# A change to a kernel

A Trainium2 kernel in Tile for eight cores. Each change is traced through the code before it is run; then its result is given, and at the end why.

## The inputs

From the reference program:

~~~python
D_MODEL = 1024
BATCH = 1
SEQ = 1024
DEPTH = 2
PLE_DIM = 256
N_EVEN = (DEPTH + 1) // 2
N_ODD = DEPTH // 2
A_WIDTH = D_MODEL // 2
A_GROUPS = 4
A_GROUP_DIM = A_WIDTH // A_GROUPS
A_CHUNK = 128
B_HEADS = 4
B_HEAD_DIM = (D_MODEL // 2) // B_HEADS
B_WIDTH = B_HEADS * B_HEAD_DIM
B_CONV = 4
B_CHUNK = 64
C_HEADS = 8
C_HEAD_DIM = D_MODEL // (2 * C_HEADS)
C_VALUE_DIM = 2 * C_HEAD_DIM
Q_BLOCK = 128
D_FF = 4 * D_MODEL
EVEN_IN = 2 * A_WIDTH + 4 * B_WIDTH + 2 * B_HEADS
NORM_EPS = 1e-6
RES_SCALE = 0.5
kernel_name = 'hybrid_gmlp_gdn_diffattn_trunk'
~~~

The reference program's inputs, by name, type and shape, before any split over the cores:

~~~text
x: bfloat16 [1, 1024, 1024]
p: bfloat16 [2, 1, 1024, 256]
ln_mix_e: bfloat16 [1, 1024]
w_in_e: bfloat16 [1, 1024, 3080]
gmlp_v_gain: bfloat16 [1, 512]
gmlp_ws: bfloat16 [1, 4, 128, 128]
gmlp_bs: bfloat16 [1, 4, 128]
gdn_conv: bfloat16 [1, 4, 1536]
gdn_a_log: bfloat16 [1, 4]
gdn_dt_bias: bfloat16 [1, 4]
gdn_out_gain: bfloat16 [1, 128]
w_out_e: bfloat16 [1, 1024, 1024]
ln_mix_o: bfloat16 [1, 1024]
w_qkv_o: bfloat16 [1, 1024, 3072]
attn_q_gain: bfloat16 [1, 64]
attn_k_gain: bfloat16 [1, 64]
diff_lambda: bfloat16 [1, 4, 64]
attn_sub_gain: bfloat16 [1, 128]
w_out_o: bfloat16 [1, 1024, 1024]
ln_mlp: bfloat16 [2, 1024]
w_mlp1: bfloat16 [2, 1024, 4096]
w_mlp2: bfloat16 [2, 4096, 1024]
ln_ple: bfloat16 [2, 1024]
w_ple_gate: bfloat16 [2, 1024, 1024]
w_ple_proj: bfloat16 [2, 256, 1024]
~~~

## The kernel

This version passes the check below. Parts that the changes do not touch are left out, as marked.

~~~python
import math
import numpy as np
import ml_dtypes
from concourse import mybir
import concourse.bass as bass
from concourse.libnrt import TRN2_NUM_CORES_PER_NODE, PhysicalAddress
from concourse.replica_groups import get_dma_mask_from_physical, logical_to_physical_core_id
bf = mybir.dt.bfloat16
f32 = mybir.dt.float32
AF = mybir.ActivationFunctionType
OP = mybir.AluOpType
AX = mybir.AxisListType
ALL = ("core_a", "core_b", "hbm")
RG = [list(range(8))]
EPS = 1e-6
LAM_INIT = 0.8 - 0.6 * math.exp(-0.3)
DBG = None
def input_shard_spec():
    return {"p": (None, None, ALL, None)}
def _consts():
    j = np.arange(128)[:, None]
    i = np.arange(128)[None, :]
# ... lines 23 to 40 left out
def kernel(tc, ins, outs):
# ... lines 42 to 49 left out
    V, S, G, PE, SY = nc.vector, nc.scalar, nc.gpsimd, nc.tensor, nc.sync
# ... lines 51 to 56 left out
    def T(shape, dt=bf, name=None, bufs=None, pool=None, tag=None):
        cnt[0] += 1
        nm = name or f"t{cnt[0]}"
        return (pool or cur[0]).tile(shape, dt, name=nm, tag=tag or nm, bufs=bufs)
    psum = [None]
    def P(dt=f32, n=512, tag="b"):
        cnt[0] += 1
        return psum[0].tile([128, n], dt, name=f"ps{cnt[0]}", tag=tag, bufs={"f": 2, "d": 4}.get(tag))
    def Pd(dt=f32, n=512):
        return P(dt, n, "d")
    def Pf(dt=f32, n=512):
        return P(dt, n, "f")
    def dbg(name, ap):
        if DBG is not None:
            DBG(tc, name, ap)
# ... lines 72 to 87 left out
    G.dma_start(out=wba[:], in_=w_in[:, :, 3072:3080])
    brow = T([1, 776], bf, "brow")
    G.dma_start(out=brow[:, 512:516], in_=ins["gdn_a_log"][:, :])
    G.dma_start(out=brow[:, 516:520], in_=ins["gdn_dt_bias"][:, :])
# ... lines 92 to 96 left out
    def rowload(ap, n):
        G.dma_start(out=rows2[rl[0]:rl[0] + n, :], in_=ap)
        rl[0] += n
        return rl[0] - n
    def const_loads():
        SY.dma_start(out=cf[:], in_=cf_d[:, :])
        SY.dma_start(out=cb[:, 128:1280], in_=cb_d[:, 128:1280])
    gi_ = {}
    def late_loads():
        G.dma_start(out=wst[:], in_=ins["gmlp_ws"][0].rearrange("g t s -> t g s"))
        G.dma_start(out=brow[:, 0:512], in_=ins["gmlp_v_gain"][:, :])
        G.dma_start(out=brow[:, 520:776], in_=ins["diff_lambda"].rearrange("o a d -> o (a d)"))
        gi_["bs"] = rowload(ins["gmlp_bs"][0], 4)
        gi_["og"] = rowload(ins["gdn_out_gain"][:, :], 1)
        gi_["mlp"] = rowload(ins["ln_mlp"].rearrange("o (k c) -> (o k) c", c=128), 16)
        gi_["ple"] = rowload(ins["ln_ple"].rearrange("o (k c) -> (o k) c", c=128), 16)
        gi_["mixo"] = rowload(ins["ln_mix_o"].rearrange("o (k c) -> (o k) c", c=128), 8)
        gi_["sg"] = rowload(ins["attn_sub_gain"][:, :], 1)
        for nm in ("q", "k"):
            gi_[nm] = rl[0]
            rl[0] += 1
            src = ins[f"attn_{nm}_gain"][:, :]
            for c in range(2):
                G.dma_start(out=rows2[gi_[nm]:gi_[nm] + 1, c * 64:c * 64 + 64], in_=src)
        for l in range(2):
            G.dma_start(out=pm[l][:], in_=ins["p"][l, 0])
    wdma = []
    gate = [None]
    gates = {}
    def after(inst, prev):
        tc.add_manual_dep(inst.ins, prev.ins.name, mybir.DependencyInfo(mybir.DependencyClass.Sync, mybir.DependencyReason.DATA),
                          reason="stream pacing")
    def wload(view, kk=8, n=512):
        t = wp.tile([128, 8, 512], bf, name=f"w{cnt[0]}", tag="w")
# ... lines 131 to 136 left out
        for a in range(2):
            d = SY.dma_start(out=dst[:, a * hk:(a + 1) * hk, :], in_=view[:, a * hk:(a + 1) * hk, :])
            if len(wdma) >= 3:
                after(d, wdma[-3])
            if gate[0] is not None:
                after(d, gate[0])
                gate[0] = None
            if len(wdma) in gates:
                after(d, gates[len(wdma)])
            wdma.append(d)
        return dst
    def cols(w, c):
        return wload(w.rearrange("(k p) n -> p k n", p=128)[:, :, c * 512:(c + 1) * 512])
# ... lines 150 to 165 left out
    psum[0] = es1.enter_context(tc.psum_pool(name="ps", bufs=2))
    def rsq(dst, src, n, eps=EPS, scale=1.0):
        pw(dst, src, n * eps)
    pw_i = [None]
    def pw(dst, src, add):
        pn, fn = dst.shape[0], dst.shape[1]
        cnt[0] += 1
        t = sb.tile([128, 16], f32, name=f"pw{cnt[0]}", tag="pw", bufs=4)
        V.tensor_scalar_add(t[0:pn, 0:fn], src, add)
        pw_i[0] = G.tensor_tensor(out=dst, in0=t[0:pn, 0:fn], in1=mhalf[0:pn, 0:fn], op=OP.pow)
    vgain = T([128, 512], bf, "vgain")
    warm = vgain[:]
    V.memset(warm, 0.0)
    wm_ps = Pf()
    def warmup(n):
        for _ in range(n):
            i_ = PE.matmul(wm_ps[:], lhsT=warm[:, 0:128], rhs=warm, start=True, stop=True)
        return i_
    warmup(5)
    mhalf = T([128, 16], f32, "mhalf")
    V.memset(mhalf[:], -0.5)
    phalf = T([128, 16], f32, "phalf")
    V.memset(phalf[:], 0.5)
# ... lines 189 to 196 left out
    bcs = T([128, 8], f32, "bcs")
    gt = T([128, 48], f32, "gt")
    w_i = warmup(6)
    def lam_const():
        bl_ps = P()
        PE.matmul(bl_ps[:, 0:256], lhsT=ones1[:], rhs=brow[:, 520:776], start=True, stop=True)
        lpr = T([128, 2, 64], f32)
        lpv = bl_ps[:, 0:256].rearrange("p (a b d) -> p a b d", a=2, b=2)
        lpc = T([128, 2, 64], f32)
        V.tensor_copy(lpc[:], lpv[:, :, 0, :])
        V.tensor_mul(lpr[:], lpv[:, :, 1, :], lpc[:])
        lsum = T([128, 2], f32)
        V.tensor_reduce(out=lsum[:], in_=lpr[:], axis=AX.X, op=OP.add)
        lex = T([128, 2], f32)
        S.activation(lex[:], lsum[:], AF.Exp)
        V.tensor_sub(nlam[:], lex[:, 1:2], lex[:, 0:1])
        V.tensor_scalar_add(nlam[:], nlam[:], -LAM_INIT)
# ... lines 214 to 216 left out
    rs = T([128, 1], f32)
    rsq(rs[:], ss[:], 1024)
    xn = T([128, 1024], bf, "xn")
    V.tensor_scalar(out=xn[:], in0=xm[:], scalar1=rs[:], scalar2=32.0, op0=OP.mult, op1=OP.mult)
# ... lines 221 to 223 left out
    rsh = T([3, 1], f32)
    rsq(rsh[:], ssh[:], 1024)
    with tc.issue_after(pw_i[0].ins):
        late_loads()
    V.tensor_mul(rsh[:], rsh[:], hmsk[:])
    xnh = T([3, 1024], bf)
    xnh_i = V.tensor_scalar(out=xnh[:], in0=xh[:], scalar1=rsh[:], scalar2=32.0, op0=OP.mult, op1=OP.mult)
    def transT(dst, src, gain=None, n=8, tg="b", split=True):
# ... lines 232 to 236 left out
        if split:
            for hf in range(2):
                k0 = hf * hn
                v_i = V.tensor_mul(dst[:, k0:k0 + 2], tv[hf][:, 0:2], gain[:, k0:k0 + 2].unsqueeze(2).to_broadcast([128, 2, 128]))
                for k in (k0 + 2, k0 + 3):
                    s_i = S.activation(dst[:, k, :], tv[hf][:, k - k0, :], AF.Copy, scale=gain[:, k:k + 1])
            return v_i, s_i
        v_i = V.tensor_mul(dst[:, 0:hn], tv[0], gain[:, 0:hn].unsqueeze(2).to_broadcast([128, hn, 128]))
        for k in range(hn, n):
            s_i = S.activation(dst[:, k, :], tv[1][:, k - hn, :], AF.Copy, scale=gain[:, k:k + 1])
        return v_i, s_i
    hnT = T([128, 8, 132], bf, "hnT")
    gme = gt1[:, G_mixe:G_mixe + 8]
# ... lines 250 to 258 left out
    def hh(t, h):
        return t[:, h * 128:(h + 1) * 128]
    def h4(t):
        return t[:].rearrange("p (h t) -> p h t", h=4)
# ... lines 263 to 265 left out
    cvp = {}
    def behind(*ins):
        st_ = ExitStack()
        for i_ in ins:
            if i_ is not None:
                st_.enter_context(tc.issue_after(i_.ins))
        return st_
    def diags(c, va, sa, lead=0):
        for b4 in range(4):
            blk = c * 4 + b4
            for j in range(4):
                tap = gt1[:, j * 12 + blk:j * 12 + blk + 1]
                if j == 3 and sa is not None:
                    with behind(sa):
                        S.activation(dg[:, j * 12 + blk, :], identb, AF.Copy, scale=tap)
                else:
                    lead -= 1
                    with behind(None if lead >= 0 else va):
                        V.tensor_scalar(out=dg[:, j * 12 + blk, :], in0=identb, scalar1=tap, scalar2=None, op0=OP.mult)
    def conv(c, w, P, va=None, sa=None, whole=True):
        with behind(va, sa):
            for half in range(2):
                pp = P()
# ... lines 289 to 308 left out
            t = T([128, 512], bf, f"silu{c}")
            last[0] = V.scalar_tensor_tensor(out=t[:], in0=th_[:], scalar=1.0, in1=cp[:], op0=OP.add, op1=OP.mult)
        return t
    last = [None]
    def hT(src, nm, eng, P):
        tp = P(bf, 1024)
        for h in range(4):
            PE.transpose(hh(tp, h), hh(src, h), identb)
        t = T([128, 512], bf, nm)
        if eng is S:
            S.copy(t[:], tp[:, 0:512])
        else:
            last[0] = V.tensor_copy(t[:], tp[:, 0:512])
        return t
# ... lines 323 to 330 left out
    KT = T([128, 512], bf, "KT")
# ... lines 332 to 334 left out
    for h in range(2):
        S.activation(jks[:], hh(K2, 2 + h), AF.Square, accum_out=n2[:, 2 + h:3 + h])
        n2_i = V.tensor_tensor_reduce(out=jk[:], in0=hh(K2, h), in1=hh(K2, h), scale=1.0, scalar=0.0, op0=OP.mult, op1=OP.add,
                               accum_out=n2[:, h:h + 1])
    kt_ps = [P(bf, 1024, "d"), P(bf, 1024, "d")]
# ... lines 340 to 353 left out
    sp = T([128, 4], f32)
    V.scalar_tensor_tensor(out=sp[:], in0=al[:], scalar=0.0, in1=ln[:], op0=OP.max, op1=OP.add)
    g = T([128, 4], f32)
    V.scalar_tensor_tensor(out=g[:], in0=sp[:], scalar=-1.0, in1=nea[:], op0=OP.mult, op1=OP.mult)
    be = T([128, 4], f32)
# ... lines 359 to 373 left out
    for h in range(4):
        with behind(k2_i):
            V.scalar_tensor_tensor(out=hh(dd, h), in0=hh(gr_ps, h), scalar=gc[:, h:h + 1], in1=dmask,
                                   op0=OP.subtract, op1=OP.add)
    Et = T([128, 512], bf, "Et")
    S.activation(Et[:], dd[:], AF.Exp)
# ... lines 380 to 387 left out
    ci = T([128, 4], f32, "ci")
    V.tensor_scalar_add(ci[:], n2[:, 0:4], 4 * EPS)
    V.reciprocal(ci[:], ci[:])
    V.tensor_mul(ci[:], ci[:], beta[:])
# ... lines 392 to 395 left out
    v0 = T([128, 4], f32)
    V.tensor_scalar(out=v0[:], in0=n2[:, 0:4], scalar1=4 * EPS, scalar2=0.25, op0=OP.add, op1=OP.mult)
    G.tensor_tensor(out=vs[:], in0=v0[:], in1=phalf[:, 0:4], op=OP.pow)
    At = T([128, 512], bf, "At")
    idb2 = identb.unsqueeze(1).to_broadcast([128, 2, 128])
    def g2(t, gi):
        return t[:, gi * 256:(gi + 1) * 256]
    def mask2(eng, l, gi):
        return eng.tensor_mul(g2(Ct[l], gi).rearrange("p (h t) -> p h t", h=2), g2(At, gi).rearrange("p (h t) -> p h t", h=2),
                       lvm[l].unsqueeze(1).to_broadcast([128, 2, 128]))
    Ct = [T([128, 512], bf, f"Ct{l}") for l in range(7)]
    X, XT = [None, None], [None, None]
# ... lines 408 to 428 left out
    for l in range(1, 7):
        fill[l] = (xt_i, x_i)
        Y = [None, None]
        for gi in range(2):
            y_ps = Pd()
            for h in range(2):
                with behind(last_mm if h == 0 else None):
                    y_mm = PE.matmul(hh(y_ps, h), lhsT=hh(g2(Ct[l], gi), h), rhs=hh(X[gi], h), start=True, stop=True)
            last_mm = y_mm
            Y[gi] = T([128, 256], bf, f"Y{gi}", bufs=2)
            x_i = S.activation(Y[gi][:], y_ps[:, 0:256], AF.Copy, scale=-1.0)
        for gi in range(2):
            if l < 6:
                z_ps = Pd()
                for h in range(2):
                    with behind(last_mm if h == 0 else None):
                        PE.matmul(hh(z_ps, h), lhsT=hh(XT[gi], h), rhs=hh(Y[gi], h), start=True, stop=True)
                nX = T([128, 256], bf, f"X{gi}", bufs=2)
# ... lines 447 to 449 left out
            for h in range(2):
                with behind(last_mm if h == 0 else None):
                    zt_mm = PE.matmul(hh(zt_ps, h), lhsT=hh(Y[gi], h), rhs=hh(XT[gi], h), start=True, stop=True)
            last_mm = zt_mm
# ... lines 454 to 456 left out
    def xt(h):
        return hh(XT[h // 2], h % 2)
    diags(2, hn_v, None)
    V2 = conv(2, wv, Pf, n2_i, kt_i)
    def hscale(src, sc, nm, beh, eng=V):
        t = T([128, 512], bf, nm)
        for h in range(4):
            with behind(beh):
                eng.tensor_scalar(out=hh(t, h), in0=hh(src, h), scalar1=sc[:, h:h + 1], scalar2=None, op0=OP.mult)
        return t
    kbe = T([128, 4], f32)
    kd = T([128, 4], f32)
    with behind(fill[1][0]):
        V.tensor_scalar_mul(kbe[:], egc[:], -1.0)
        V.tensor_mul(kd[:], ci[:], edf[:])
    Kbe = hscale(K2, kbe, "Kbe", fill[2][0])
    glI = T([128, 4, 128], bf, "glI")
    for h in range(4):
        with behind(ct_g):
            G.tensor_scalar(out=glI[:, h, :], in0=identb, scalar1=egl[:, h:h + 1], scalar2=None, op0=OP.mult)
    Vb = hscale(V2, vs, "Vb", ct_g, G)
# ... lines 478 to 480 left out
    def a2a(dst, src):
        with tc.collective(replica_groups=RG, shared_outs=[dst], sems=1) as cc:
            (recv,) = cc.sems
            inc = cc.remote_dma_broadcast_einops(dst, src, remote_sem=recv, rearrange="R p S f -> S p R f")
            return cc.wait_inc(recv, inc, acquire=[dst])
    def pmm(ps, lhs, w, ks):
        for k in ks:
            PE.matmul(ps[:], lhsT=lhs[:, k, :], rhs=w[:, k, :], start=(k == 0), stop=(k == 7))
# ... lines 489 to 512 left out
    U = T([128, 512], bf, "U")
    V.tensor_copy(U[:], u_ps[:])
    cp = Pf()
    def conv_q(b4):
        for j in range(4):
            PE.matmul(hh(cp, b4), lhsT=pT[:, b4, j:j + 128], rhs=dg[:, j * 12 + b4, :], start=(j == 0), stop=(j == 3))
    conv_q(0)
    conv_q(1)
    snd = T([128, 8, 192], bf, "snd")
    sv = snd[:].rearrange("p (h a) c -> p h a c", a=2)
    m_ps, b_ps = P(), Pd()
    for h in range(4):
        PE.matmul(hh(m_ps, h), lhsT=identb, rhs=glI[:, h, :], start=True, stop=False)
        PE.matmul(hh(m_ps, h), lhsT=hh(Wn, h), rhs=hh(Kd, h), start=False, stop=True)
    S.copy(sv[:, :, 0, 0:128], h4(m_ps))
    for h in range(4):
        PE.matmul(hh(b_ps, h), lhsT=hh(Kd, h), rhs=hh(U, h), start=True, stop=True)
    V.tensor_copy(sv[:, :, 1, 0:128], sv[:, :, 0, 0:128])
    V.tensor_copy(snd[:, :, 128:192], b_ps[:].rearrange("p (s c) -> p s c", c=64))
    rcv = T([128, 8, 192], bf, "rcv")
    a2a(rcv[:], snd[:])
    conv_q(2)
    conv_q(3)
    th_ = T([128, 512], bf, "tanh", bufs=2)
    S.activation(th_[:], cp[:], AF.Tanh, scale=0.5)
    Q2 = T([128, 512], bf, "silu0")
    V.scalar_tensor_tensor(out=Q2[:], in0=th_[:], scalar=1.0, in1=cp[:], op0=OP.add, op1=OP.mult)
    vps = P()
    pmm(vps, hv, wu[1], range(8))
    Qd = T([128, 512], bf, "Qd")
    for h in range(4):
        V.tensor_scalar(out=hh(Qd, h), in0=hh(Q2, h), scalar1=egc[:, h:h + 1], scalar2=None, op0=OP.mult)
    gl_i = S.activation(vg[:], vps[:], AF.Gelu_apprx_tanh)
    qt_ps = Pd(bf, 1024)
    for h in range(4):
        PE.transpose(hh(qt_ps, h), hh(Q2, h), identb)
    QT = T([128, 512], bf, "QT")
    qt_i = V.tensor_copy(QT[:], qt_ps[:, 0:512])
    ups, zps = Pf(), Pf()
    pmm(ups, hv, wu[0], (0, 1))
    res = T([128, 8, 64], bf, "res")
    V.memset(res[:, 0, :], 0.0)
    e2 = T([128, 4], f32)
    V.memset(e2[:], 0.0)
    QKt = T([128, 512], bf, "QKt")
    qk_ps = Pd()
    V.tensor_copy(res[:, 1, :], rcv[:, 0, 128:192])
    for r in range(1, 7):
        s_ps = Pd()
        prev = rcv[:, 0, 128:192] if r == 1 else res[:, r, :]
        PE.matmul(s_ps[:, 0:64], lhsT=rcv[:, r, 0:128], rhs=prev, start=True, stop=True)
        if r == 1:
            for h in range(4):
                PE.matmul(hh(qk_ps, h), lhsT=hh(KT, h), rhs=hh(QT, h), start=True, stop=True)
        else:
            pmm(ups, hv, wu[0], (r,))
        V.tensor_add(res[:, r + 1, :], s_ps[:, 0:64], rcv[:, r, 128:192])
        if r < 5:
            h = r - 1
            V.scalar_tensor_tensor(out=hh(QKt, h), in0=hh(qk_ps, h), scalar=ci[:, h:h + 1], in1=hh(Et, h), op0=OP.mult, op1=OP.mult)
    S0 = T([128, 8, 64], bf, "S0")
    a2a(S0[:], res[:])
    pmm(ups, hv, wu[0], (7,))
    S.activation(ug[:], ups[:], AF.Gelu_apprx_tanh)
    pt_ps = Pd()
    for h in range(4):
        PE.matmul(hh(pt_ps, h), lhsT=hh(Qd, h), rhs=identb, start=True, stop=False)
        PE.matmul(hh(pt_ps, h), lhsT=hh(Wn, h), rhs=hh(QKt, h), start=False, stop=True)
    Pt = T([128, 512], bf, "Pt")
    pt_i = S.copy(Pt[:], pt_ps[:])
    st = T([128, 4, 6], f32)
    mvv = T([128, 4, 2], f32)
    for q in range(4):
        V.bn_stats(st[:, q, :], vg[:, q * 128:(q + 1) * 128])
        V.bn_aggr(mvv[:, q, :], st[:, q, :])
    rv = T([128, 4], f32)
    pw(rv[:], mvv[:, :, 1], EPS)
    bc_ps = P()
    PE.matmul(bc_ps[:], lhsT=ones1[:], rhs=brow[:, 0:512], start=True, stop=True)
    S.copy(vgain[:], bc_ps[:])
    gt2_ps = P(bf, 1024)
    PE.transpose(gt2_ps[:, 0:48], rows2[:, :], identb[0:48, 0:48])
    V.tensor_copy(gt[:], gt2_ps[:, 0:48])
    wsp = Pd(bf, 1024)
    for q in range(4):
        PE.transpose(hh(wsp, q), wst[:, q, :], identb)
    wsT = T([128, 4, 128], bf)
    V.tensor_mul(wsT[:], wsp[:, 0:512].rearrange("p (g t) -> p g t", g=4), inclb.unsqueeze(1).to_broadcast([128, 4, 128]))
    pmm(zps, hv, wz, range(8))
    S.activation(zt[:], zps[:], AF.Tanh, scale=0.5)
    vn = T([128, 512], bf)
    for h in range(4):
        V.tensor_tensor_reduce(out=jk[:], in0=hh(Q2, h), in1=hh(Q2, h), scale=1.0, scalar=0.0, op0=OP.mult, op1=OP.add,
                               accum_out=n2[:, 4 + h:5 + h])
    for q in range(4):
        V.tensor_scalar(out=hh(vn, q), in0=hh(vg, q), scalar1=mvv[:, q, 0:1], scalar2=rv[:, q:q + 1], op0=OP.subtract, op1=OP.mult)
    V.tensor_mul(vn[:], vn[:], vgain[:])
    V.tensor_scalar(out=e2[:], in0=n2[:, 4:8], scalar1=EPS * 128 * 128, scalar2=4 * EPS * EPS * 128 * 128, op0=OP.mult, op1=OP.add)
    V.scalar_tensor_tensor(out=zs[:], in0=zt[:], scalar=1.0, in1=zps[:], op0=OP.add, op1=OP.mult)
    S0f = S0[:].rearrange("p (h a) c -> p h (a c)", a=2)
    o_ps = [Pd(), Pd()]
    def oh(h):
        return hh(o_ps[h // 2], h % 2)
    for h in range(4):
        PE.matmul(oh(h), lhsT=hh(QKt, h), rhs=hh(U, h), start=True, stop=False)
        PE.matmul(oh(h), lhsT=hh(Pt, h), rhs=S0f[:, h, :], start=False, stop=True)
    sps = P()
    for q in range(4):
        PE.matmul(hh(sps, q), lhsT=wsT[:, q, :], rhs=hh(vn, q), start=True, stop=True)
    cat = T([128, 1024], bf, "cat")
    so = T([128, 4], f32)
    og = T([128, 512], bf)
    ro = T([128, 4], f32)
    jk3 = T([128, 128], bf)
    for h in range(4):
        S.activation(jk3[:], oh(h), AF.Square, accum_out=so[:, h:h + 1])
    pproj(0, None)
    for p in (1, 0):
        c2 = slice(2 * p, 2 * p + 2)
        V.tensor_mul(og[:, p * 256:p * 256 + 256], o_ps[p][:, 0:256], zs[:, p * 256:p * 256 + 256])
    for p in (0, 1):
        c2 = slice(2 * p, 2 * p + 2)
        V.tensor_add(so[:, c2], so[:, c2], e2[:, c2])
        G.tensor_tensor(out=ro[:, c2], in0=so[:, c2], in1=mhalf[:, c2], op=OP.pow)
    for q in range(4):
        V.scalar_tensor_tensor(out=hh(cat, q), in0=hh(sps, q), scalar=gt[:, gi_['bs'] + q:gi_['bs'] + q + 1], in1=hh(ug, q),
                               op0=OP.add, op1=OP.mult)
    catT = T([128, 8, 128], bf, "catT", pool=sb)
    tpc = Pf(bf, 1024)
    for k in range(4):
        PE.transpose(hh(tpc, k), hh(cat, k), identb)
    S.copy(catT[:, 0:4, :], tpc[:, 0:512].rearrange("p (k t) -> p k t", t=128))
    tpg = Pf(bf, 1024)
    for h in range(4):
        V.tensor_scalar(out=cat[:, 512 + h * 128:640 + h * 128], in0=hh(og, h), scalar1=ro[:, h:h + 1],
                        scalar2=math.sqrt(128.0), op0=OP.mult, op1=OP.mult)
        PE.transpose(hh(tpg, h), cat[:, 512 + h * 128:640 + h * 128], identb)
    V.tensor_scalar(out=catT[:, 4:8, :], in0=tpg[:, 0:512].rearrange("p (k t) -> p k t", t=128),
                    scalar1=gt[:, gi_['og']:gi_['og'] + 1], scalar2=0.5, op0=OP.mult, op1=OP.mult)
    manual.__exit__(None, None, None)
    gdn_es.close()
    cur[0] = es.enter_context(tc.sbuf_pool(name="late", bufs=1, reuse_waits="tile"))
    def outproj(lhs, ws, resid, l):
        h = T([128, 1024], f32, f"h_{l}", tag="h", bufs=2)
        hb = T([128, 1024], bf, "hb", bufs=2)
        for n in range(2):
            ps = P()
            pmm(ps, lhs, ws[n], range(8))
            sl_ = slice(n * 512, (n + 1) * 512)
            V.tensor_add(hb[:, sl_], ps[:], resid[:, sl_])
            rest.append(lambda ps=ps, sl_=sl_: V.tensor_add(h[:, sl_], ps[:], resid[:, sl_]))
            if n == 0:
                rest.pop()()
        return h, hb
    def sumsq(h, nm, after_i):
        s_ = T([128, 1], f32, nm)
        with behind(after_i):
            S.activation(junk[:], h[:], AF.Square, accum_out=s_[:])
        return s_
    rest = []
    def turn(hb, gain, nm):
        hT_ = T([128, 8, 128], bf, "hT", bufs=2)
        v_i, s_i = transT(hT_[:], hb, gain)
        with behind(v_i):
            while rest:
                rest.pop(0)()
        return hT_, sumsq(hb, nm, s_i)
    early = []
    def turn_half(hT_, hb, gain, hf, mm):
        if hT_ is None:
            hT_ = T([128, 8, 128], bf, "hT", bufs=2)
        tp = P(bf, 1024)
        k0 = hf * 4
        with behind(mm):
            for k in range(4):
                t_i = PE.transpose(hh(tp, k), hb[:, (k0 + k) * 128:(k0 + k + 1) * 128], identb)
        nv = 4 if hf else 2
        v_i = V.tensor_mul(hT_[:, k0:k0 + nv], tp[:, 0:nv * 128].rearrange("p (k t) -> p k t", t=128),
                           gain[:, k0:k0 + nv].unsqueeze(2).to_broadcast([128, nv, 128]))
        s_i = None
        for k in range(nv, 4):
            s_i = S.activation(hT_[:, k0 + k, :], hh(tp, k), AF.Copy, scale=gain[:, k0 + k:k0 + k + 1])
        with behind(v_i):
            while rest:
                rest.pop(0)()
        s_ = T([128, 1], f32, "ssh", bufs=4)
        with behind(s_i):
            S.activation(junk[:, hf * 512:hf * 512 + 512], hb[:, hf * 512:hf * 512 + 512], AF.Square, accum_out=s_[:])
        return hT_, s_, t_i
    def mlp(h, hb, l):
        hT_, s_ = turn(hb, gt[:, gi_['mlp'] + 8 * l:gi_['mlp'] + 8 * l + 8], f"ssm{l}")
        r2 = T([128, 1], f32, f"r2{l}")
        V.tensor_scalar(out=r2[:], in0=s_[:], scalar1=1.0 / 1024, scalar2=EPS, op0=OP.mult, op1=OP.add)
        V.reciprocal(r2[:], r2[:])
        aT = T([128, 32, 128], bf, "aT")
        for c in range(8):
            if l == 0 and c == 0:
                for z in range(2):
                    gates[len(wdma) + 2 + z] = qt_i
                    gates[len(wdma) + 4 + z] = pt_i
            if l == 1 and c == 0:
                for z in range(2):
                    gates[len(wdma) + 10 + z] = otr_i
            w = cols(ins["w_mlp1"][l], c)
            ps = P()
            for f in range(4):
                for k in range(8):
                    PE.matmul(ps[:, f * 128:(f + 1) * 128], lhsT=w[:, k, f * 128:(f + 1) * 128], rhs=hT_[:, k, :],
                              start=(k == 0), stop=(k == 7))
            rl_ = T([128, 512], bf, "rl", bufs=2)
            S.activation(rl_[:], ps[:], AF.Relu)
            V.tensor_mul(aT[:, c * 4:(c + 1) * 4, :].rearrange("p k t -> p (k t)"), rl_[:], rl_[:])
        h2 = T([128, 1024], f32, f"h2_{l}", tag="h", bufs=2)
        h2b = T([128, 1024], bf, "hb", bufs=2)
        r_h = h
        w2 = ins["w_mlp2"][l].rearrange("(c k p) n -> p c k n", p=128, k=8)
        for n in range(2):
            ps = P()
            sl_ = slice(n * 512, (n + 1) * 512)
            for c in range(4):
                w = wload(w2[:, c, :, sl_])
                if n == 1 and c == 3:
                    early.append(turn_half(None, h2b, gt[:, gi_['ple'] + 8 * l:gi_['ple'] + 8 * l + 8], 0, None))
                for k in range(8):
                    PE.matmul(ps[:], lhsT=aT[:, c * 8 + k, :], rhs=w[:, k, :], start=(c + k == 0), stop=(c * 8 + k == 31))
            V.scalar_tensor_tensor(out=h2b[:, sl_], in0=ps[:], scalar=r2[:], in1=h[:, sl_], op0=OP.mult, op1=OP.add)
            rest.append(lambda ps=ps, sl_=sl_: V.scalar_tensor_tensor(out=h2[:, sl_], in0=ps[:], scalar=r2[:], in1=r_h[:, sl_],
                                                                      op0=OP.mult, op1=OP.add))
            if n == 0:
                rest.pop()()
        return h2, h2b
    every = []
    def ple(h, hb, l, last_=False):
        ws = [cols(ins["w_ple_gate"][l], n) for n in range(2)]
        if last_:
            for n in range(2):
                e_ = wp.tile([128, 8, 512], bf, name=f"every{n}", tag="w")
                G.memset(e_[:], 0.0)
                every.append(e_)
        hT_, s0, _ = early.pop()
        pss = [P(), P()]
        def gate_mm(n, ks, mm):
            for k in ks:
                with behind(mm):
                    mm = PE.matmul(pss[n][:], lhsT=hT_[:, k, :], rhs=ws[n][:, k, :], start=(k == 0), stop=(k == 7))
            return mm
        mm = gate_mm(0, range(4), None)
        _, s1_, mm = turn_half(hT_, hb, gt[:, gi_['ple'] + 8 * l:gi_['ple'] + 8 * l + 8], 1, mm)
        mm = gate_mm(1, range(4), mm)
        mm = gate_mm(0, range(4, 8), mm)
        mm = gate_mm(1, range(4, 8), mm)
        V.tensor_add(s0[:], s0[:], s1_[:])
        r = T([128, 1], f32, f"rp{l}")
        rsq(r[:], s0[:], 1024)
        V.tensor_scalar_mul(r[:], r[:], 16.0)
        h3 = T([128, 1024], f32, f"h3_{l}", tag="h", bufs=2)
        h3b = T([128, 1024], bf, "hb", bufs=2)
        r_h = h
        prev = None
        for n in range(2):
            ps = pss[n]
            sl_ = slice(n * 512, (n + 1) * 512)
            tg = T([128, 512], bf, "tg", bufs=2)
            S.activation(tg[:], ps[:], AF.Tanh, scale=r[:])
            tm = T([128, 512], f32, "sq", bufs=2)
            with behind(prev):
                V.scalar_tensor_tensor(out=tm[:], in0=tg[:], scalar=1.0, in1=pp_sb[l][:, sl_], op0=OP.add, op1=OP.mult)
            prev = V.tensor_add(h3b[:, sl_], tm[:], h[:, sl_])
            if not last_:
                rest.append(lambda tm=tm, sl_=sl_: V.tensor_add(h3[:, sl_], tm[:], r_h[:, sl_]))
        return h3, h3b
    es1.close()
    es1 = ExitStack()
    psum[0] = es1.enter_context(tc.psum_pool(name="psB", bufs=8))
    h, hb = outproj(catT, wo, xm, 0)
    h, hb = mlp(h, hb, 0)
    dbg("h2", h)
    h, hb = ple(h, hb, 0)
    dbg("h3", h)
    wpp.append(wload(ins["w_ple_proj"][1].rearrange("(k p) n -> p k n", p=128), 2, 1024))
    qk0 = T([128, 8, 256], bf, "qk0")
    qk1 = T([128, 8, 256], bf, "qk1")
    vr = T([128, 8, 128], bf, "vr")
    for t_, z0, z1 in ((qk0, 64, 128), (qk1, 0, 64)):
        G.memset(t_[z0:z1], 0.0)
        G.memset(t_[z0:z0 + 2, :, 0:128], 1.0)
        SY.dma_start(out=t_[z0:z0 + 2, :, 128:256], in_=sl_d[bass.ds(pid, 1), :, :].rearrange("o a (b t) -> (o a) b t", t=128))
    hT1, s1 = turn(hb, gt[:, gi_['mixo']:gi_['mixo'] + 8], "ss1")
    r1 = T([128, 1], f32)
    rsq(r1[:], s1[:], 1024)
    V.tensor_scalar_mul(r1[:], r1[:], 32.0)
    epr = T([128, 1], f32)
    V.tensor_scalar(out=epr[:], in0=s1[:], scalar1=EPS / 1024, scalar2=EPS * EPS, op0=OP.mult, op1=OP.add)
    gq = T([128, 1], f32)
    V.tensor_scalar_mul(gq[:], gt[:, gi_['q']:gi_['q'] + 1], 64 ** -0.5)
    qsnd = T([128, 8, 384], bf, "qsnd")
    def qk_proj(c, last_mm):
        w = cols(ins["w_qkv_o"][0], c)
        ps = P()
        for k in range(8):
            with behind(last_mm):
                last_mm = PE.matmul(ps[:], lhsT=hT1[:, k, :], rhs=w[:, k, :], start=(k == 0), stop=(k == 7))
        return ps, last_mm
    def qk_stat(ps):
        sq = T([128, 512], f32, "sq", bufs=2)
        S.activation(sq[:], ps[:], AF.Square)
        n8 = T([128, 8], f32, "n8", bufs=2)
        V.tensor_reduce(out=n8[:], in_=sq[:].rearrange("p (s d) -> p s d", d=64), axis=AX.X, op=OP.add)
        m8 = T([128, 8], f32, "m8", bufs=2)
        last[0] = V.tensor_scalar(out=m8[:], in0=n8[:], scalar1=1.0 / 64, scalar2=epr[:], op0=OP.mult, op1=OP.add)
        G.tensor_tensor(out=m8[:], in0=m8[:], in1=mhalf[:, 0:8], op=OP.pow)
        return m8
    def qk_apply(ps, m8, after_i):
        qn = T([128, 512], bf, "qn", bufs=3)
        with behind(after_i):
            V.tensor_mul(qn[:].rearrange("p (s d) -> p s d", d=64), ps[:].rearrange("p (s d) -> p s d", d=64),
                         m8[:].unsqueeze(2).to_broadcast([128, 8, 64]))
        return qn
    def qk_out(c, qn, last_mm):
        tp = P(bf, 1024)
        for b in range(4):
            with behind(last_mm):
                last_mm = PE.transpose(hh(tp, b), hh(qn, b), identb)
        off = 0 if c < 2 else 128
        h0 = (c % 2) * 4
        gg = gq[:] if c < 2 else gt[:, gi_['k']:gi_['k'] + 1]
        S.activation(qsnd[:, h0:h0 + 4, off:off + 128], tp[:, 0:512].rearrange("p (h t) -> p h t", h=4), AF.Copy, scale=gg)
        return last_mm
    last_mm, stat, pend = None, None, []
    for c in (2, 3, 0, 1, 4, 5):
        ps, last_mm = qk_proj(c, last_mm)
        if c < 4:
            now = (c, ps, qk_stat(ps))
            if stat:
                pend.append((stat[0], qk_apply(*stat[1:], last[0])))
            stat = now
        else:
            if stat:
                pend.append((stat[0], qk_apply(*stat[1:], None)))
                stat = None
            V.tensor_scalar(out=qsnd[:, (c - 4) * 4:(c - 4) * 4 + 4, 256:384], in0=ps[:].rearrange("p (h t) -> p h t", h=4),
                            scalar1=r1[:], scalar2=None, op0=OP.mult)
        if c in (0, 1, 4):
            last_mm = qk_out(*pend.pop(0), last_mm)
    last_mm = qk_out(*pend.pop(0), last_mm)
    pproj(1, None)
    lam_const()
    wps = P()
    with behind(last_mm):
        for _ in range(6):
            PE.matmul(wps[:], lhsT=hT1[:, 0, :], rhs=hT1[:, 0:4, :].rearrange("p k t -> p (k t)"), start=True, stop=True)
    with tc.collective(replica_groups=RG, shared_outs=[qk0[0:64], qk1[64:128], vr[:]], sems=3) as cc:
        parts = [(qk0[0:64], qsnd[0:64, :, 0:256]), (qk1[64:128], qsnd[64:128, :, 0:256]), (vr[:], qsnd[:, :, 256:384])]
        inc = [cc.remote_dma_broadcast_einops(dst, src, remote_sem=sem, rearrange="R p S f -> S p R f")
               for (dst, src), sem in zip(parts, cc.sems)]
        for (dst, _), sem, n in zip(parts, cc.sems, inc):
            cc.wait_inc(sem, n, acquire=[dst])
    es1.close()
    es2 = ExitStack()
    ps2 = es2.enter_context(tc.psum_pool(name="ps2", bufs=3))
    ps3 = es2.enter_context(tc.psum_pool(name="ps3", bufs=2))
    osnd = T([128, 8, 128], bf, "osnd")
    first_s = [None]
    qk = [qk0, qk1]
    def sbank(nm):
        return ps2.tile([128, 1024], f32, name=nm, tag="s")
    class Blocks:
        def __init__(self, ids):
            self.ids = ids
            self.n = len(ids)
            self.big = ids[0] >= 4
            self.end = ids[0] in (2, 3)
            nm_ = "_".join(map(str, ids))
            self.name = nm_
            self.nm = [T([128, 2], f32, f"nm{i}") for i in ids]
            self.l = [T([128, 2], f32, f"l{i}") for i in ids]
            self.ss = T([128, self.n], f32, f"ss{nm_}")
            self.ls = T([128, self.n], f32, f"ls{nm_}")
            self.r = T([128, self.n], f32, f"r{nm_}")
            self.off, c = [], 0
            for i in ids:
                self.off.append(c)
                c += (i + 1) * 128
            self.p, self.ln = [None, None], []
        def score(self, rs):
            t = sbank(f"sc{self.name}_{rs[0]}")
            self.sc = t
            for r in rs:
                for i, c0 in zip(self.ids, self.off):
                    c0 = c0 + r * 512 if len(rs) == 2 else c0
                    for b0 in range(0, i + 1, 4):
                        nb = min(4, i + 1 - b0)
                        end = b0 + nb == i + 1
                        mm = PE.matmul(t[:, c0 + b0 * 128:c0 + (b0 + nb) * 128].rearrange("p (b t) -> p b t", t=128),
                                       lhsT=qk[r][:, i, 0:128], rhs=qk[r][:, b0:b0 + nb, 128:256], start=True, stop=not end)
                        if first_s[0] is None:
                            first_s[0] = mm
                        if end:
                            PE.matmul(t[:, c0 + i * 128:c0 + i * 128 + 128], lhsT=identb, rhs=qmask, start=False, stop=True)
            for x, (i, c0) in enumerate(zip(self.ids, self.off)):
                w_ = (i + 1) * 128
                if len(rs) == 2:
                    V.tensor_reduce(out=self.nm[x][:], in_=t[:].rearrange("p (r c) -> p r c", r=2)[:, :, c0:c0 + w_],
                                    axis=AX.X, op=OP.max, negate=True)
                else:
                    V.tensor_reduce(out=self.nm[x][:, rs[0]:rs[0] + 1], in_=t[:, 0:w_], axis=AX.X, op=OP.max, negate=True)
        def exp(self, rs):
            if len(rs) == 2:
                q_ = T([128, 1024], bf, "pq", bufs=2)
                self.p = [q_[:, 0:512], q_[:, 512:1024]]
            else:
                self.p[rs[0]] = T([128, 1024], bf, "p_", bufs=4)[:]
            for r in rs:
                for x, (i, c0) in enumerate(zip(self.ids, self.off)):
                    w_ = (i + 1) * 128
                    s0 = c0 + r * 512 if len(rs) == 2 else c0
                    S.activation(self.p[r][:, c0:c0 + w_], self.sc[:, s0:s0 + w_], AF.Exp, bias=self.nm[x][:, r:r + 1],
                                 accum_out=self.l[x][:, r:r + 1])
                    if r == 0:
                        ln_ = T([128, 1], f32, "ln_", bufs=4)
                        G.tensor_mul(ln_[:], self.l[x][:, 0:1], nlam[:])
                        self.ln.append(ln_)
        def ratio(self):
            self.d = []
            for x in range(self.n):
                ra = T([128, 1], f32, "ra", bufs=4)
                V.reciprocal(ra[:], self.l[x][:, 1:2])
                d_ = T([128, 128], bf, "d_", bufs=4)
                V.tensor_scalar(out=d_[:], in0=identb, scalar1=ra[:], scalar2=self.ln[x][:], op0=OP.mult, op1=OP.mult)
                self.d.append(d_)
                G.tensor_mul(self.ls[:, x:x + 1], self.l[x][:, 0:1], self.l[x][:, 0:1])
            self.at = T([128, 1024], bf, "at", bufs=2)
            if self.end:
                self.t = sbank(f"ao{self.name}")
        def mix(self, part):
            blk = [(x, b) for x, i in enumerate(self.ids) for b in range(i + 1)][part * 4:part * 4 + 4]
            self.a = self.t[:, 0:512] if self.end else ps3.tile([128, 512], f32, name=f"ap{self.name}_{part}", tag="a")[:]
            if part == 0:
                for _ in range(2):
                    PE.matmul(self.a, lhsT=identb, rhs=cb[:, 0:512], start=True, stop=True)
            for y, (x, b) in enumerate(blk):
                js = slice(self.off[x] + b * 128, self.off[x] + (b + 1) * 128)
                PE.matmul(hh(self.a, y), lhsT=self.p[0][:, js], rhs=identb, start=True, stop=False)
                PE.matmul(hh(self.a, y), lhsT=self.p[1][:, js], rhs=self.d[x][:], start=False, stop=True)
            self.w = len(blk) * 128
        def evac(self, part, eng):
            dst, src = self.at[:, part * 512:part * 512 + self.w], self.a[:, 0:self.w]
            if eng is S:
                S.copy(dst, src)
            else:
                V.tensor_copy(dst, src)
        def value(self):
            self.o = self.t[:, 512:1024] if self.end else ps3.tile([128, 512], f32, name=f"op{self.name}", tag="a")[:]
            y = 0
            PE.matmul(self.o[:, 256:512], lhsT=identb, rhs=cb[:, 0:256], start=True, stop=True)
            for x, i in enumerate(self.ids):
                for j in range(i + 1):
                    self.vmm = PE.matmul(hh(self.o, x), lhsT=self.at[:, (y + j) * 128:(y + j + 1) * 128], rhs=vr[:, j, :],
                              start=(j == 0), stop=(j == i))
                y += i + 1
                jk2 = T([128, 128], f32, "jk2", bufs=2)
                S.activation(jk2[:], hh(self.o, x), AF.Square, accum_out=self.ss[:, x:x + 1])
            if not self.end:
                oc = T([128, 256], f32, "oc", bufs=2)
                S.copy(oc[:, 0:128 * self.n], self.o[:, 0:128 * self.n])
                self.o = oc
            G.tensor_scalar(out=self.ls[:], in0=self.ls[:], scalar1=128 * EPS, scalar2=None, op0=OP.mult)
            G.tensor_add(self.ss[:], self.ss[:], self.ls[:])
            G.tensor_tensor(out=self.r[:], in0=self.ss[:], in1=mhalf[:, 0:self.n], op=OP.pow)
        def scale(self, eng):
            for x, i in enumerate(self.ids):
                if not self.end:
                    G.tensor_scalar(out=osnd[:, i, :], in0=hh(self.o, x), scalar1=self.r[:, x:x + 1], scalar2=None, op0=OP.mult)
                elif eng is S:
                    S.activation(osnd[:, i, :], hh(self.o, x), AF.Copy, scale=self.r[:, x:x + 1])
                else:
                    V.tensor_scalar(out=osnd[:, i, :], in0=hh(self.o, x), scalar1=self.r[:, x:x + 1], scalar2=None, op0=OP.mult)
    b7, b10, b6, b5, b4, b3, b2 = (Blocks(i_) for i_ in ([7], [1, 0], [6], [5], [4], [3], [2]))
    with ExitStack():
        b7.score([0])
        b7.exp([0])
        b7.score([1])
        b7.exp([1])
        b10.score([0, 1])
        b10.exp([0, 1])
        b6.score([0])
        b7.ratio()
        b6.exp([0])
        b6.score([1])
        b7.mix(0)
        b7.evac(0, S)
        b10.ratio()
        b6.exp([1])
        b5.score([0])
        b7.mix(1)
        b7.evac(1, V)
        b5.exp([0])
        b6.ratio()
        b10.mix(0)
        b10.evac(0, V)
        b5.score([1])
        b7.value()
        b6.mix(0)
        b6.evac(0, S)
        b5.exp([1])
        b7.scale(S)
        b4.score([0])
        b6.mix(1)
        b6.evac(1, V)
        b5.ratio()
        b4.exp([0])
        b10.value()
        b4.score([1])
        b5.mix(0)
        b5.evac(0, S)
        b4.exp([1])
        b10.scale(S)
        b6.value()
        b3.score([0, 1])
        b5.mix(1)
        b5.evac(1, V)
        b4.ratio()
        b3.exp([0, 1])
        b6.scale(S)
        b2.score([0, 1])
        b4.mix(0)
        b4.evac(0, V)
        b5.value()
        b2.exp([0, 1])
        b4.mix(1)
# ... lines 1043 to 1056 left out
    wps = ps3.tile([128, 512], f32, name="wps", tag="a")
    with behind(b2.vmm, b3.vmm):
        for _ in range(10):
            PE.matmul(wps[:], lhsT=identb, rhs=cb[:, 0:512], start=True, stop=True)
# ... lines 1061 to 1067 left out
    for k in range(8):
        otr_i = PE.transpose(tpo[:, k * 128:(k + 1) * 128], orc[:, k, :], identb)
    V.tensor_scalar(out=oT[:], in0=tpo[:].rearrange("p (k t) -> p k t", t=128), scalar1=gt[:, gi_['sg']:gi_['sg'] + 1],
                    scalar2=(1.0 - LAM_INIT) * math.sqrt(128.0), op0=OP.mult, op1=OP.mult)
    for z in range(2):
        gates[len(wdma) + 2 + z] = first_s[0]
    h, hb = outproj(oT, [cols(ins["w_out_o"][0], n) for n in range(2)], h, 1)
    dbg("h4", h)
    h, hb = mlp(h, hb, 1)
    dbg("h5", h)
    h, hb = ple(h, hb, 1, True)
    with tc.collective(replica_groups=RG, shared_outs=[e_[:] for e_ in every], sems=2) as cc:
        for n in range(2):
            sl_ = slice(n * 512, (n + 1) * 512)
            recv = cc.sems[n]
            for arm in tc.SwitchCoreId([mybir.EngineType.Pool], n=2 * TRN2_NUM_CORES_PER_NODE):
# ... lines 1084 to 1086 left out
                to = PhysicalAddress.from_phys(phys[0])
                cc.remote_dma(every[n][:, rank], hb[:, sl_], remote_sem=recv, pid=to.pnc, routing_id=to.rid,
                              dma_engine_mask=masks[rank])
                if rank == 0:
# ... lines 1091 to 1095 left out
~~~

## The check

Each version is built for the chip and then run in the instruction-level simulator with its race detector on. The run must end, and the outputs must be finite and agree with the reference within bounds. A version can fail by a data race, a semaphore race, a deadlock, NaN or inf, wrong values, a read of memory that it has not written, or a refusal by the build. The simulator fills memory that was never written with NaN and refuses most reads of bytes that still belong to an earlier tile. Tile gives a tile its slot at its first write; tiles of one tag take their slots in the order in which the code first writes them, while other ready work may be reordered; a deadlock over slots is found when the kernel is built.

## Change 1, to the kernel above

~~~diff
--- before.py
+++ after.py
@@ -692,13 +692,10 @@
         s_i = None
         for k in range(nv, 4):
             s_i = S.activation(hT_[:, k0 + k, :], hh(tp, k), AF.Copy, scale=gain[:, k0 + k:k0 + k + 1])
-        with behind(v_i):
-            while rest:
-                rest.pop(0)()
         s_ = T([128, 1], f32, "ssh", bufs=4)
         with behind(s_i):
             S.activation(junk[:, hf * 512:hf * 512 + 512], hb[:, hf * 512:hf * 512 + 512], AF.Square, accum_out=s_[:])
-        return hT_, s_, t_i
+        return hT_, s_, t_i, v_i
     def mlp(h, hb, l):
         hT_, s_ = turn(hb, gt[:, gi_['mlp'] + 8 * l:gi_['mlp'] + 8 * l + 8], f"ssm{l}")
         r2 = T([128, 1], f32, f"r2{l}")
@@ -711,8 +708,8 @@
                     gates[len(wdma) + 2 + z] = qt_i
                     gates[len(wdma) + 4 + z] = pt_i
             if l == 1 and c == 0:
-                for z in range(2):
-                    gates[len(wdma) + 10 + z] = otr_i
+                for z in range(3):
+                    gates[len(wdma) + 11 + z] = otr_i
             w = cols(ins["w_mlp1"][l], c)
             ps = P()
             for f in range(4):
@@ -749,7 +746,8 @@
                 e_ = wp.tile([128, 8, 512], bf, name=f"every{n}", tag="w")
                 G.memset(e_[:], 0.0)
                 every.append(e_)
-        hT_, s0, _ = early.pop()
+        hT_, s0, _, v_i = early.pop()
+        V.tensor_scalar(out=s0[:], in0=s0[:], scalar1=1.0 / 256, scalar2=4 * EPS, op0=OP.mult, op1=OP.add)
         pss = [P(), P()]
         def gate_mm(n, ks, mm):
             for k in ks:
@@ -757,14 +755,17 @@
                     mm = PE.matmul(pss[n][:], lhsT=hT_[:, k, :], rhs=ws[n][:, k, :], start=(k == 0), stop=(k == 7))
             return mm
         mm = gate_mm(0, range(4), None)
-        _, s1_, mm = turn_half(hT_, hb, gt[:, gi_['ple'] + 8 * l:gi_['ple'] + 8 * l + 8], 1, mm)
+        _, s1_, mm, v_i = turn_half(hT_, hb, gt[:, gi_['ple'] + 8 * l:gi_['ple'] + 8 * l + 8], 1, mm)
         mm = gate_mm(1, range(4), mm)
         mm = gate_mm(0, range(4, 8), mm)
         mm = gate_mm(1, range(4, 8), mm)
-        V.tensor_add(s0[:], s0[:], s1_[:])
         r = T([128, 1], f32, f"rp{l}")
-        rsq(r[:], s0[:], 1024)
-        V.tensor_scalar_mul(r[:], r[:], 16.0)
+        with behind(v_i):
+            v_i = V.tensor_scalar(out=s1_[:], in0=s1_[:], scalar1=1.0 / 256, scalar2=s0[:], op0=OP.mult, op1=OP.add)
+        G.tensor_tensor(out=r[:], in0=s1_[:], in1=mhalf[:, 0:1], op=OP.pow)
+        with behind(v_i):
+            while rest:
+                rest.pop(0)()
         h3 = T([128, 1024], f32, f"h3_{l}", tag="h", bufs=2)
         h3b = T([128, 1024], bf, "hb", bufs=2)
         r_h = h
@@ -859,7 +860,7 @@
     lam_const()
     wps = P()
     with behind(last_mm):
-        for _ in range(6):
+        for _ in range(2):
             PE.matmul(wps[:], lhsT=hT1[:, 0, :], rhs=hT1[:, 0:4, :].rearrange("p k t -> p (k t)"), start=True, stop=True)
     with tc.collective(replica_groups=RG, shared_outs=[qk0[0:64], qk1[64:128], vr[:]], sems=3) as cc:
         parts = [(qk0[0:64], qsnd[0:64, :, 0:256]), (qk1[64:128], qsnd[64:128, :, 0:256]), (vr[:], qsnd[:, :, 256:384])]
~~~

### Trace

1. The diff, hunk by hunk.
 - `turn_half`: the `rest` flush under `behind(v_i)` goes, and the return grows from three values to four by `v_i`, a VectorE instruction.
 - `mlp`, `l == 1`: the gate keys change from `len(wdma) + 10 + z`, z in 0..1, to `len(wdma) + 11 + z`, z in 0..2, still on `otr_i`.
 - `ple` head: a four-way unpack of `early.pop()`, and a new in-place VectorE op on `s0` (tag "ssh").
 - `ple` middle: `V.tensor_add`, `rsq` and `V.tensor_scalar_mul` are replaced by one in-place VectorE op on `s1_` and one GpSimd pow into `r`. The flush moves here.
 - The `wps` warm-up loop shrinks from 6 to 2 matmuls on one PSUM tile.

2. Does every caller match the new arity? Two calls are printed. `early.append(turn_half(None, h2b, ...))` stores the whole tuple, and `hT_, s0, _, v_i = early.pop()` takes four. `_, s1_, mm, v_i = turn_half(...)` takes four, with `mm` = `t_i`, the last transpose, as before. `v_i` is assigned on both paths of `turn_half`, so the unpack holds.

3. What did the flush in the first call (hf = 0) drain? By hand for l = 0: `outproj` appends the n = 0 lambda and `if n == 0: rest.pop()()` runs it; n = 1 stays. `turn` at the head of `mlp` drains that one. In the w2 loop, n = 0 appends and pops at once. At n = 1, c = 3 the early `turn_half` therefore meets an empty list. The same holds for l = 1, whose `outproj` and `turn` repeat the pattern. Removing that flush drops no work.

4. The second call (hf = 1) used to drain the n = 1 lambda, which writes `h2[:, 512:1024]` from `ps`, `r2` and `r_h`. Who reads that half? In `ple`, `prev = V.tensor_add(h3b[:, sl_], tm[:], h[:, sl_])` at n = 1, and the later h3 lambda through `r_h`. The new flush, `while rest: rest.pop(0)()`, stands before the `for n in range(2)` loop, so the write is traced before both reads and Tile orders them. The lambda binds `ps` and `sl_` as defaults, and takes `h2`, `r2`, `r_h` from the finished `mlp` call; the `r_h` of `ple` is another scope's name. No read meets unwritten bytes.

5. The w2 `ps` of n = 1 now lives longer. Can the eight slots of "psB" run out and block? First writes in code order from there: ps(n=0), ps(n=1), the early tp, `pss[0]` in `gate_mm(0, range(4))`, the hf = 1 tp, `pss[1]`. As the early tp is written inside the n = 1 group, its position against ps(n=1) may shift, but the count is six. The next P() in code comes after the flush. Older c-loop banks are freed by their Relu. What the flush waits for is the `s1_` op, which needs the Square of hb and hf = 1's `v_i`, neither of which needs ps(n=1)'s slot back. No cycle closes.

6. Tag "h" with bufs=2: could a third tile demand a slot while the delayed lambda still reads the oldest? For l = 0 the tiles are h_0, h2_0, h3_0. The lambda reads h_0 and writes h2_0. h3_0's first write is in a lambda appended in `ple`'s loop and run in the next `turn`. That comes after the flush, so h_0's last reader is traced before h3_0 asks. For l = 1 h3 is never written, since `if not last_` guards it. The h slots hold.

7. The statistic. Old: r = 16 · (s0 + s1 + 1024·EPS)^-0.5. New: s0' = s0/256 + 4·EPS; s1' = s1/256 + s0' = (s0 + s1 + 1024·EPS)/256, as 1024/256 = 4; pow -0.5 gives 16 · (s0 + s1 + 1024·EPS)^-0.5. The two are the same number up to rounding. `mhalf[:, 0:1]` holds -0.5 from `V.memset(mhalf[:], -0.5)`.

8. Legality and producers of the new operands. `s0` and `s1_` are SBUF fp32 [128,1], each fully written by the Square's `accum_out=s_[:]`. `scalar2=s0[:]` is a [P,1] scalar operand beside an immediate, a form used already in `qk_stat` with `epr`. The Trainium skill, under VectorE scalar operands, describes exactly these two kinds. In-place unit reads overlap their output exactly. The pow on GpSimd reads only SBUF and writes `r`, so the rule that GpSimd cannot touch PSUM is not met.

9. Are the two in-place writes ordered? The `s0` op writes before `s1_`'s op reads it on the same engine. The Trainium skill warns that a [P,1] scalar written by one VectorE op can be read stale by the next VectorE op when there is no semaphore between them. Both accesses are traced tile accesses, outside `tile_critical`, so Tile supplies that semaphore. The GpSimd pow reads `s1_` after VectorE wrote it, and Tanh reads `r` after GpSimd: traced tile dependencies. The "ssh" tag has four slots and two tiles per layer, so l = 0's and l = 1's four fit without reuse.

10. Do the `behind` edges form a cycle? The first is from hf = 1's `v_i` to the `s1_` op, and the second from the `s1_` op to the lambda; all are VectorE and later in code. `v_i` needs the hf = 1 transposes, which need `h2b` n = 1 and the first gate matmuls. The early `s0` op needs only the hf = 0 Square, which needs the ScalarE copies of the early tp. With hf = 1, nv = 4, so `s_i` stays None, and `behind` skips None. Nothing upstream of any of these needs the lambda's `h2` half. Acyclic.

11. Gates at l = 1. Let N = `len(wdma)` at c = 0. Each `cols` call with the printed loop adds two DMAs, so c = 0 is N, N+1; c = 5 is N+10, N+11; c = 6 is N+12, N+13. Gated now: the second half of c = 5 and both of c = 6; formerly both of c = 5. Could SY wait for ever on `otr_i`? The output transposes precede `outproj`'s use of `oT`, and they depend on attention, not on these later weights. The keys do not meet the `first_s` keys, which were M+2 and M+3 with N = M+4. DMA N+10 without the gate still writes its tile under Tile's slot dependency. Part of `wload` is left out, but the gate lookup itself is printed.

12. The shorter `wps` loop: each matmul has `start=True, stop=True`, nothing printed reads `wps`, and its operand `hT1` was written by `turn`. Only activity time changes, not data.

13. Weighing. The riskiest new access is the delayed write of `h2[:, 512:1024]` against the h3b add, closed by the flush standing before the `for n in range(2)` loop. The arithmetic of `r` agrees, slots suffice, and no wait is circular. The forecast is that the check passes.

Verdict before the run: it passes the check (chance of passing: 94 in 100).

### Result

The version passed the check.

## Why change 1 passed

A near version was refused by the build:

~~~text
AssertionError: tensor_scalar on nc.gpsimd: op0=add and op1=pow must each be one of bypass, add, subtract, mult, max, min, is_equal, is_gt, is_ge, is_le, is_lt, the Pool engine's TENSOR_SCALAR op set (neuron-cc: NCC_IXCG966 "Instruction engine check failed (Pool)"; a bit-vector op pair is a Vector-engine-only form there, NCC_IBIR766). not_equal and the bit-vector ops run on nc.vector.tensor_scalar; divide, pow, mod and abs_max on neither engine's tensor_scalar
~~~

From that version to this one:

~~~diff
--- before.py
+++ after.py
@@ -748,4 +748,5 @@
                 every.append(e_)
         hT_, s0, _, v_i = early.pop()
+        V.tensor_scalar(out=s0[:], in0=s0[:], scalar1=1.0 / 256, scalar2=4 * EPS, op0=OP.mult, op1=OP.add)
         pss = [P(), P()]
         def gate_mm(n, ks, mm):
@@ -761,6 +762,6 @@
         r = T([128, 1], f32, f"rp{l}")
         with behind(v_i):
-            v_i = V.tensor_scalar(out=s0[:], in0=s0[:], scalar1=s1_[:], scalar2=1.0 / 256, op0=OP.add, op1=OP.mult)
-        G.tensor_scalar(out=r[:], in0=s0[:], scalar1=4 * EPS, scalar2=-0.5, op0=OP.add, op1=OP.pow)
+            v_i = V.tensor_scalar(out=s1_[:], in0=s1_[:], scalar1=1.0 / 256, scalar2=s0[:], op0=OP.mult, op1=OP.add)
+        G.tensor_tensor(out=r[:], in0=s1_[:], in1=mhalf[:, 0:1], op=OP.pow)
         with behind(v_i):
             while rest:
~~~

The likeliest place to break was the inverse root. It now needs eps added, a scale and a power, and the power runs on GpSimd.

The near version fused two of these in `G.tensor_scalar(out=r[:], in0=s0[:], scalar1=4 * EPS, scalar2=-0.5, op0=OP.add, op1=OP.pow)`. The build's message names that pair, `op0=add and op1=pow`, and gives the rule: the Pool engine's tensor_scalar has a fixed op set, and pow is in neither engine's tensor_scalar.

Here the eps goes into VectorE's mult and add on `s0`, the sum into VectorE's mult and add on `s1_`, and the power is `G.tensor_tensor(..., in1=mhalf[:, 0:1], op=OP.pow)`. The passing kernel already used that form, in `pw` and for `ro`. The rule on tensor_scalar is from the message; that tensor_tensor accepts pow is from the passing code.

The value is unchanged: (s0 + s1)/256 + 4·EPS to the power -0.5 is 16·(s0 + s1 + 1024·EPS)^-0.5.

The delayed `rest` flush still precedes the `for n in range(2)` loop of `ple`, so the second half of `h2` is written before `tensor_add` into `h3b` reads it. No simulator pass settles this on a chip.

The trace in hindsight. The forecast was right. Steps 4 and 7 support it: the flush before the loop, and the equal statistic. One clause is false: step 5 says that the early tp's position against ps(n=1) may shift. Both tiles carry tag "b", and tiles of one tag are first written in code order, so ps(n=1), written from c = 0, always comes first; the count of six is unaffected. Recounted: six PSUM tiles against eight slots, four "ssh" tiles against four, gate keys N+11 to N+13 being the second half of c = 5 and both halves of c = 6.

Step 8 is thin: it cleared the pow on GpSimd by memory alone ("reads only SBUF"), while the deciding question was which instruction may carry pow. The passing kernel's `G.tensor_tensor` with `op=OP.pow` answers it. Step 11 rests partly on left-out lines of `wload`; the pass settles that no gate deadlocks in the build or simulator.

To carry over. When a change fuses or splits a power on GpSimd, check the op against that instruction's own op set as well as the memory of its operands: here pow is refused in tensor_scalar and accepted in tensor_tensor.
